# A change to a kernel

A Trainium2 kernel in Tile. Each change is traced through the code before it is run; then its result is given, and at the end why.

## The inputs

From the reference program:

~~~python
D_MODEL = 1024
BATCH = 1
SEQ = 1024
DEPTH = 1
CHUNK = 64
Q_BLOCK = 128
POOL_WINDOWS = (2, 4, 8, 16)
N_POOL_GROUPS = len(POOL_WINDOWS)
POOL_GROUP_DIM = D_MODEL // 8
POOL_DIM = N_POOL_GROUPS * POOL_GROUP_DIM
N_HEADS = 8
HEAD_DIM = D_MODEL // 16
V_HEAD_DIM = 2 * HEAD_DIM
QK_DIM = N_HEADS * 2 * HEAD_DIM
V_DIM = N_HEADS * V_HEAD_DIM
IN_DIM = POOL_DIM + 2 * QK_DIM + V_DIM
D_FF = 4 * D_MODEL
N_BRANCHES = 2
EPS = 1e-6
kernel_name = "hybrid_pool_diffattn_gated_encoder"
_drawn_inputs = setup_inputs
def setup_inputs(seed: int = 0) -> dict:
    key = jax.random.key(seed)
    ks = jax.random.split(key, 20)
    f32 = jnp.float32
    def nrm(k, shape, fan_in):
        return jax.random.normal(k, shape, f32) * (fan_in ** -0.5)
    def gain(k, shape):
        return 1.0 + 0.05 * jax.random.normal(k, shape, f32)
    return {
        "x": jax.random.normal(ks[0], (BATCH, SEQ, D_MODEL), f32),
        "g_mix": gain(ks[1], (DEPTH, D_MODEL)),
        "w_in": nrm(ks[2], (DEPTH, D_MODEL, IN_DIM), D_MODEL),
        "w_pool_grp": nrm(ks[3], (DEPTH, N_POOL_GROUPS, POOL_GROUP_DIM, POOL_GROUP_DIM), POOL_GROUP_DIM),
        "pool_scale": gain(ks[4], (DEPTH, POOL_DIM)),
        "g_q": gain(ks[5], (DEPTH, HEAD_DIM)),
        "g_k": gain(ks[6], (DEPTH, HEAD_DIM)),
        "lambda_qk": 0.1 * jax.random.normal(ks[7], (DEPTH, 4, HEAD_DIM), f32),
        "g_sub": gain(ks[8], (DEPTH, V_HEAD_DIM)),
        "w_branch_pool": nrm(ks[9], (DEPTH, POOL_DIM, D_MODEL), POOL_DIM),
        "w_branch_attn": nrm(ks[10], (DEPTH, V_DIM, D_MODEL), V_DIM),
        "w_gate": nrm(ks[11], (DEPTH, D_MODEL, N_BRANCHES * D_MODEL), D_MODEL),
        "b_gate": 0.01 * jax.random.normal(ks[12], (DEPTH, N_BRANCHES * D_MODEL), f32),
        "w_out": nrm(ks[13], (DEPTH, D_MODEL, D_MODEL), D_MODEL),
        "g_ffn": gain(ks[14], (DEPTH, D_MODEL)),
        "w_up": nrm(ks[15], (DEPTH, D_MODEL, D_FF), D_MODEL),
        "w_down": nrm(ks[16], (DEPTH, D_FF, D_MODEL), D_FF),
    }
def setup_inputs(seed=0):
    import zlib
    import numpy as np
    out = dict(_drawn_inputs(seed))
    spreads = {}
    factors = {'pool_scale': 2.671, 'g_q': 2.828, 'g_k': 2.782, 'g_sub': 2.739, 'b_gate': 8.0}
    for name, (base, spread) in spreads.items():
        noise = np.random.default_rng([zlib.crc32(name.encode()), seed]).standard_normal(out[name].shape)
        drawn = base * np.exp(spread * noise) if base else spread * noise
        out[name] = __import__('jax').numpy.asarray(drawn.astype(out[name].dtype))
    for name, factor in factors.items():
        out[name] = (out[name] * factor).astype(out[name].dtype)
    return out
~~~

## The kernel

This version passes the check below. Parts that the changes do not touch are left out, as marked.

~~~python
from contextlib import ExitStack
import concourse.bass as bass
import concourse.tile as tile
from concourse import mybir
from concourse.masks import make_identity
from concourse._compat import with_exitstack
F32 = mybir.dt.float32
F32R = mybir.dt.float32r
I32 = mybir.dt.int32
AF = mybir.ActivationFunctionType
ALU = mybir.AluOpType
AX = mybir.AxisListType
PSUM = bass.MemoryType.PSUM
DRAM = bass.MemoryType.DRAM
P = 128
S = 1024
D = 1024
NT = S // P
NK = D // P
H = 8
HD = 64
POOLD = 512
WINDOWS = (2, 4, 8, 16)
EPS = 1e-6
MASKED = 1.0e30
BIG = 3.0e38
LAMBDA_INIT = 0.2
N_U, N_W, N_RAW, N_V = 11, 8, 2, 6
N_FW, N_FR, N_FO = 4, 2, 2
N_Q, N_QN = 2, 3
N_Z, N_S, N_T, N_F = 2, 2, 2, 1
N_YU = 5
N_QKVW = 8 * H
START = "x0 g n0 w0 w1 w2u w3u x1 s0p s1 x2 s2p s3 x3"
NX = [-2, -1, 0, 0, 0, 1, 2, 3]
LX = [-2, -2, -2, -2, 0, 0, 1, 1]
FU = 170
N_SC = 8
G_DIST, G_COLS = 1, 2
O = "B1 C2 H7 D4 R8 E5 F6 W-2 A0"
ORDER = [(w[0], int(w[1:])) for w in O.split()]
G_FIRST, G_Z = 13, 13
F_FROM, F_PACE, F_UNITS = 4, 0.5, 34
A_RAW = {
# ... lines 45 to 47 left out
O_TAIL = "a0 70 n0 71 n1 72 n2 40 s0 n3 73 41 s1 42 t0 s2 43 t1 s3"
A_ROOM = {"1": 1, "2": 0, "6": 1, "5": 0, "3": 1, "7": 0, "4": 1}
N_OP, N_E1, N_E2, N_R1, N_R2 = 8, 11, 6, 4, 3
# ... lines 51 to 72 left out
):
# ... lines 74 to 78 left out
    const = ctx.enter_context(tc.tile_pool(name="const", bufs=1))
    dram = ctx.enter_context(tc.tile_pool(name="dram", bufs=1, space=DRAM))
    ops = ctx.enter_context(ExitStack())
    wpool = ops.enter_context(tc.tile_pool(name="wpool", bufs=1))
    mix = ctx.enter_context(ExitStack())
    hp0 = [mix.enter_context(tc.tile_pool(name=f"hp0{i}", bufs=4)) for i in "ab"]
    hp1 = mix.enter_context(tc.tile_pool(name="hp1", bufs=8))
    fwpool = mix.enter_context(tc.tile_pool(name="fwpool", bufs=N_FW))
    rpool = mix.enter_context(tc.tile_pool(name="rpool", bufs=N_RAW))
    fp = mix.enter_context(tc.tile_pool(name="fp", bufs=1))
    attn = mix.enter_context(ExitStack())
    fq = attn.enter_context(tc.tile_pool(name="fq", bufs=1))
    up = attn.enter_context(tc.tile_pool(name="up", bufs=N_U))
    ps_z = mix.enter_context(tc.tile_pool(name="ps_z", bufs=N_Z, space=PSUM))
    ps_f = mix.enter_context(tc.tile_pool(name="ps_f", bufs=N_F, space=PSUM))
    hcount = [0]
    def htile(shape, dt, name, th):
        if th == 0:
            hcount[0] += 1
        return (hp1 if th else hp0[(hcount[0] - 1) // 4 % 2]).tile(shape, dt, tag="H", name=name)
    def ut(shape, dt, name):
        return up.tile(shape, dt, tag="U", name=name)
    def raw(shape, name):
        return rpool.tile(shape, F32, tag="raw", name=name)
    def f(ap):
        return ap.bitcast(F32)
    def split(hi, lo, src, lo_eng=None):
        nc.scalar.copy(hi, src)
        return (lo_eng or nc.vector).tensor_tensor(lo, src, f(hi), op=ALU.subtract)
    def mm3(ps, lhs_hi, lhs_lo, rhs_hi, rhs_lo, first, last, more=False):
        kw = {"skip_group_check": True} if more else {}
        nc.tensor.matmul(ps, lhs_hi, rhs_hi, start=first, stop=False, **kw)
        nc.tensor.matmul(ps, lhs_hi, rhs_lo, start=False, stop=False, **kw)
        return nc.tensor.matmul(ps, lhs_lo, rhs_hi, start=False, stop=last, **kw)
    wcount = [0]
    def wt(shape, name, dt=F32R):
        wcount[0] += 1
        if wcount[0] > N_QKVW and (wcount[0] - N_QKVW - 1) % (N_W + N_FW) >= N_W:
            return fw_tile(shape, name, dt)
        return w_tile(shape, name, (wcount[0] - 1 - (N_QKVW if wcount[0] > N_QKVW else 0)) % (N_W if wcount[0] <= N_QKVW else N_W + N_FW) // 4 % 2, dt)
    def w_tile(shape, name, i, dt=F32R):
        return wpool.tile(shape, dt, tag=f"W{int(i)}", name=name, bufs=N_W // 2)
    def fw_tile(shape, name, dt=F32R):
        return fwpool.tile(shape, dt, tag="fw", name=name)
    def fo_tile(name):
        return fp.tile([P, 528], F32, tag="fo", name=name, bufs=N_FO)
    def fr_tile(shape, name):
        return fp.tile(shape, F32, tag="fr", name=name, bufs=N_FR)
    def fu_tile(name):
        return fq.tile([P, S], F32, tag="fu", name=name)
    def load_cols(src, c0, name, nk=NK):
        rw = raw([P, nk, P], f"r{name}")
        nc.sync.dma_start(rw, src[0 : nk * P, c0 : c0 + P].rearrange("(kk p) c -> p kk c", p=P))
        ws = []
        for j in range(0, nk, 4):
            w = wt([P, 2, 4, P], f"w{name}_{j}")
            split(w[:, 0], w[:, 1], rw[:, j : j + 4, :], nc.gpsimd)
            ws.append(w)
        return ws
    def load_cols2(src, c0, name):
        rw = raw([P, 4, 2 * P], f"r{name}")
        nc.sync.dma_start(rw, src[0 : 4 * P, c0 : c0 + 2 * P].rearrange("(kk p) c -> p kk c", p=P))
        ws = []
        for j in range(2):
            w = wt([P, 2, 4, P], f"w{name}_{j}")
            split(w[:, 0], w[:, 1], rw[:, :, j * P : (j + 1) * P], nc.gpsimd)
            ws.append([w])
        return ws
    def load_rows(src, r0, c0, name, tile_fn):
        rw = raw([P, 2, 512], f"r{name}")
        nc.sync.dma_start(rw, src[r0 : r0 + 2 * P, c0 : c0 + 512].rearrange("(kk p) c -> p kk c", p=P))
        ws = []
        for j in range(2):
            w = tile_fn([P, 2, 512], f"w{name}_{j}")
            split(w[:, 0], w[:, 1], rw[:, j, :], nc.gpsimd)
            ws.append(w)
        return ws
    def proj_T(ps, ws, rhs, th, nk=NK):
        for k in range(nk):
            w = ws[k // 4]
            r_hi, r_lo = rhs(k, th)
            mm3(ps, w[:, 0, k % 4, :], w[:, 1, k % 4, :], r_hi, r_lo, k == 0, k == nk - 1)
        return ps
    def load_split(src, r0, name, tile_fn, scale=None):
        rw = raw([P, S], f"r{name}") if scale is None else wt([P, S], f"r{name}", F32)
        nc.sync.dma_start(rw, src[r0 : r0 + P, :])
# ... lines 165 to 177 left out
    def gate(gts, c):
        for gt, c0, c1 in gts:
            nc.sync.dma_start(gt, g_dram[c * P : (c + 1) * P, c0:c1])
            nc.scalar.activation(gt, gt, AF.Sigmoid, bias=zero)
    def whole(g):
        return [(g, 0, S)], [g[:, 0:512], g[:, 512:S]]
    def pair(t):
        return t[:, 0, :], t[:, 1, :]
    def branch_pool(d, ws, ps_fn):
        m = htile([P, S], F32, f"mp{d}", 1)
        for th in range(2):
            ps = proj_T(ps_fn(f"bp{d}_{th}"), ws, lambda k, th: pair(ypT[k][th]), th, nk=4)
            nc.scalar.copy(m[:, th * 512 : (th + 1) * 512], ps)
        mp.append(m)
    identf = const.tile([P, P], F32, name="identf")
    make_identity(nc, identf)
    mhalf = const.tile([P, NT], F32, name="mhalf")
    nc.gpsimd.memset(mhalf, -0.5)
    ones = const.tile([P, P], F32R, name="ones")
    nc.gpsimd.memset(f(ones), 1.0)
    inv = const.tile([P, 16], F32, name="inv")
    for i in range(16):
        nc.gpsimd.memset(inv[:, i : i + 1], 1.0 / (i + 1))
    cols = const.tile([P, 32], F32, name="cols")
    gs = const.tile([P, 1], F32, name="gs")
    zero = const.tile([P, 1], F32, name="zero")
    y_dram = dram.tile([D, S], F32, name="y_dram")
    r_dram = dram.tile([H, S], F32, name="r_dram")
    p_dram = dram.tile([POOLD, S], F32, name="p_dram")
    g_dram = dram.tile([2 * D, S], F32, name="g_dram")
    yd = dram.tile([S, D], F32, name="yd")
    def rsq(dst, ss, n, c):
        nc.vector.tensor_scalar(dst, ss, c, EPS, op0=ALU.mult, op1=ALU.add)
        nc.gpsimd.tensor_tensor(dst, dst, mhalf[:, :n], op=ALU.pow)
    def norm_transpose(xt, gb, t, dst, hn, small, banks, halves=False):
        th, c0 = t // 4, (t % 4) * P
        ss = small.tile([P, 1], F32, tag="ss", name=f"ss{t}", bufs=2)
        rs = small.tile([P, 1], F32, tag="rs", name=f"rs{t}", bufs=2)
        if halves:
            s1 = small.tile([P, 1], F32, tag="ss1", name=f"ss1{t}")
# ... lines 218 to 227 left out
        for j in range(2):
# ... lines 229 to 231 left out
            ps = trp.tile([P, 512], F32, tag=trtag, name=f"hps{t}_{j}")
# ... lines 233 to 239 left out
    def alloc_T(tile_fn, prefix, th):
        return {
            (kp, th, hl): tile_fn([P, 2, 512], F32R, f"{prefix}{kp}_{th}_{hl}", th)
            for kp in range(NK // 2)
            for hl in range(2)
        }
    def fill_w(src, c0, name):
        ws = []
        for j in range(2):
            rw = fr_tile([P, 4, P], f"fr{name}_{j}")
            nc.sync.dma_start(
                rw, src[j * 512 : (j + 1) * 512, c0 : c0 + P].rearrange("(kk p) c -> p kk c", p=P)
            )
            w = fw_tile([P, 2, 4, P], f"fw{name}_{j}")
            split(w[:, 0], w[:, 1], rw, nc.gpsimd)
            ws.append(w)
        return ws
    nb = [0]
    def spare_bank(name):
        nb[0] += 1
        pool, tag = (ps_f, "f") if nb[0] % 3 == 0 else (ps_z, "z")
        return pool.tile([P, 512], F32, tag=tag, name=name)
    def fill_bank(name):
        return ps_f.tile([P, 512], F32, tag="f", name=name)
    def fill_proj(ws, th, name, bank_fn=fill_bank):
        ps = bank_fn(name)
        for k in range(NK):
            w = ws[k // 4]
            mm3(
                ps, w[:, 0, k % 4, :], w[:, 1, k % 4, :],
                hT[k // 2, th, 0][:, k % 2, :], hT[k // 2, th, 1][:, k % 2, :], k == 0, k == NK - 1,
            )
        return ps
    def pool_group(g):
# ... lines 274 to 277 left out
        wg = fq.tile([P, 2, P], F32R, tag="wg", name=f"wgrp{g}")
        split(wg[:, 0, :], wg[:, 1, :], rg, nc.gpsimd)
        u = fu_tile(f"u{g}")
        for th in range(2):
            ps = fill_proj(ws, th, f"u{g}_{th}")
            nc.scalar.copy(u[:, th * 512 : (th + 1) * 512], ps)
            n0 = 16 * th
            src = u[:, 512 * th - n0 : 512 * (th + 1)]
            n = 512 + n0
            cur, sh = src, 1
            while sh < win:
                nxt = fo_tile(f"sum{g}_{th}_{sh}")
                nc.gpsimd.tensor_copy(nxt[:, 0:sh], cur[:, 0:sh])
                nc.vector.tensor_tensor(nxt[:, sh:n], cur[:, sh:n], cur[:, 0 : n - sh], op=ALU.add)
                cur = nxt
                sh *= 2
            e = 0
            if th == 0:
                e = win - 1
                nc.vector.tensor_tensor(cur[:, 0:e], cur[:, 0:e], inv[:, 0:e], op=ALU.mult)
                nc.vector.tensor_tensor(cur[:, 0:e], cur[:, 0:e], src[:, 0:e], op=ALU.subtract)
            e += n0
            nc.vector.scalar_tensor_tensor(
                cur[:, e:n], cur[:, e:n], 1.0 / win, src[:, e:n], op0=ALU.mult, op1=ALU.subtract
            )
            m = fq.tile([P, 2, 512], F32R, tag="mx", name=f"mix{g}_{th}")
            split(m[:, 0, :], m[:, 1, :], cur[:, n0:n])
            yield
            ps = ps_f.tile([P, 512], F32, tag="f", name=f"yp{g}_{th}")
            mm3(ps, wg[:, 0, :], wg[:, 1, :], m[:, 0, :], m[:, 1, :], True, True)
            yp = fo_tile(f"yps{g}_{th}")
            nc.scalar.activation(yp[:, 0:512], ps, AF.Copy, scale=cols[:, 16 + g : 17 + g])
            nc.scalar.dma_start(p_dram[g * P : (g + 1) * P, th * 512 : (th + 1) * 512], yp[:, 0:512])
    def gate_cols(c):
        ws = fill_w(w_gate, c * P, f"gate{c}")
        for th in range(2):
            ps = fill_proj(ws, th, f"g{c}_{th}", spare_bank if c >= G_Z else fill_bank)
            fo = fo_tile(f"go{c}_{th}")
            nc.scalar.activation(fo[:, 0:512], ps, AF.Identity, bias=cols[:, c : c + 1])
            nc.scalar.dma_start(g_dram[c * P : (c + 1) * P, th * 512 : (th + 1) * 512], fo[:, 0:512])
            yield
    def gates():
        for c in range(2 * NK - 2):
            yield from gate_cols(c)
        for gen in [gate_cols(c) for c in (2 * NK - 2, 2 * NK - 1)] * 2:
            next(gen)
            yield
    def fillers():
        gate_units = gates()
        for _ in range(G_FIRST):
            next(gate_units)
            yield
        for g in range(4):
            for _ in pool_group(g):
                yield
                next(gate_units)
                yield
        for _ in gate_units:
            yield
    with ExitStack() as ph:
        sp = ph.enter_context(tc.tile_pool(name="sp", bufs=1))
        ps_s = ph.enter_context(tc.tile_pool(name="ps_s", bufs=N_S, space=PSUM))
        ps_o = ph.enter_context(tc.tile_pool(name="ps_o", bufs=1, space=PSUM))
        ps_t = ph.enter_context(tc.tile_pool(name="ps_t", bufs=N_T, space=PSUM))
        def s1(shape, dt, name, tag, bufs=1):
            return sp.tile(shape, dt, tag=tag, name=name, bufs=bufs)
        xs = {}
        def utf(shape, name):
            return ut(shape, F32, name)
        def kv_tiles(h):
            K = [ut([P, 2, 512], F32R, f"K{h}_{i}") for i in range(2)]
            V = [ut([P, 4, 2, P], F32R, f"V{h}_{i}") for i in range(2)]
            KV[h] = (K, V)
        def load_x(t):
            xs[t] = ut([P, D], F32, f"x{t}")
            for c in range(0, D, 512 if t == 0 else D):
                e = c + 512 if t == 0 else D
                nc.sync.dma_start(xs[t][:, c:e], x[t * P : (t + 1) * P, c:e])
# ... lines 356 to 358 left out
        def load_w(h, kp, raw_fn=raw):
            rw = raw_fn([P, 2, 384], f"rqkv{h}_{kp}")
            for i in range(2):
                nc.sync.dma_start(
                    rw[:, i, :].rearrange("p (s c) -> p s c", s=3),
                    w_qkv[:, 2 * kp + i, :, h * P : (h + 1) * P],
                )
            raws[h, kp] = rw
        def norm_x(t):
            if t % 4 == 0:
                hT.update(alloc_T(htile, "hT", t // 4))
            if FU >> t & 1:
                hn = fu_tile(f"hn{t}")
            else:
                hn = ut([P, D], F32, f"hn{t}")
            banks = [(ps_t, "tr"), (ps_s, "sc")][: 2 if t < N_SC else 1]
            norm_transpose(xs.pop(t), gmb, t, hT, hn, sp, banks, t == 0)
        def split_w(h, kp, eng):
            rw = raws.pop((h, kp))
            for i in range(2):
                w = wt([P, 2, 384], f"wqkv{h}_{2 * kp + i}")
                split(w[:, 0, :], w[:, 1, :], rw[:, i, :], eng)
                Wh.setdefault(h, []).append(w)
        KV = {}
        hT = {}
# ... lines 384 to 391 left out
                split_w(0, int(w[1]), nc.gpsimd if w[2:] else nc.vector)
            elif w[0] == "g":
                gmb = ut([P, D], F32, "gmb")
                nc.sync.dma_start(gmb, g_mix[0].partition_broadcast(P))
        rows = sp.tile([32, P], F32, name="rows")
        nc.gpsimd.memset(rows, 0.0)
        nc.sync.dma_start(rows[0:16, :], b_gate[0].rearrange("(r p) -> r p", p=P))
        nc.sync.dma_start(rows[16:20, :], pool_scale[0].rearrange("(r p) -> r p", p=P))
        nc.sync.dma_start(rows[20:21, :], g_sub)
        gqk = sp.tile([P, 2, HD], F32, name="gqk")
        nc.sync.dma_start(gqk[:, 0, :], g_q[0].partition_broadcast(P))
        nc.sync.dma_start(gqk[:, 1, :], g_k[0].partition_broadcast(P))
        lqk = s1([P, 4, HD], F32, "lqk", "oq")
        nc.sync.dma_start(lqk, lambda_qk[0].partition_broadcast(P))
        dist = sp.tile([P, S], F32, name="dist")
        def distances():
            di = ut([P, S], I32, "di")
            nc.gpsimd.iota(di, pattern=[[-1, S]], base=S - P, channel_multiplier=1)
            nc.scalar.activation(dist, di, AF.Abs)
            nc.gpsimd.memset(dist[0:64, S - 64 : S], MASKED)
        def columns():
            cols_ps = ps_t.tile([P, 512], F32, tag="tr", name="cols_ps")
            nc.tensor.transpose(cols_ps[:, 0:32], rows, identf[0:32, 0:32])
            nc.vector.tensor_copy(cols, cols_ps[:, 0:32])
            nc.vector.tensor_scalar(gs, cols[:, 20:21], 1.0 - LAMBDA_INIT, None, op0=ALU.mult)
        def small_params():
            nc.vector.scalar_tensor_tensor(
                gg, gqk[:, 0, :], HD ** -0.5, gqk[:, 1, :], op0=ALU.mult, op1=ALU.mult
            )
            nc.vector.tensor_tensor(lp, lqk[:, 0:4:2, :], lqk[:, 1:4:2, :], op=ALU.mult)
            nc.vector.tensor_reduce(ls, lp, axis=AX.X, op=ALU.add)
            nc.scalar.activation(ls, ls, AF.Exp)
            nc.vector.scalar_tensor_tensor(
                nlam, ls[:, 1:2], -LAMBDA_INIT, ls[:, 0:1], op0=ALU.add, op1=ALU.subtract
            )
        gg = sp.tile([P, HD], F32, name="gg")
        lp = sp.tile([P, 2, HD], F32, name="lp")
        ls = sp.tile([P, 2], F32, name="ls")
        nlam = sp.tile([P, 1], F32, name="nlam")
# ... lines 431 to 433 left out
        SS = {}
        gghs = {}
        def head_start(h):
            gghs[h] = sp.tile([P, HD], F32, tag="ggh", name=f"ggh{h}", bufs=2)
            nc.gpsimd.tensor_scalar(gghs[h], gg, -(2.0 ** (h + 1)), None, op0=ALU.mult)
            kv_tiles(h)
            Zs[h] = sp.tile([P, 2, NT], F32, tag="Z", name=f"Z{h}", bufs=2)
            SS[h] = sp.tile([P, NT], F32, tag="SS", name=f"SS{h}", bufs=2)
        def stage_qkv(h, t):
            th, c0 = t // 4, (t % 4) * P
            z = ps_z.tile([P, 512], F32, tag="z", name=f"z{h}_{t}")
            st[h, t] = {"z": z}
            for k in range(NK):
                l_hi = hT[k // 2, th, 0][:, k % 2, c0 : c0 + P]
                l_lo = hT[k // 2, th, 1][:, k % 2, c0 : c0 + P]
                w = Wh[h][k]
                mm3(z[:, 0:384], l_hi, l_lo, w[:, 0, :], w[:, 1, :], k == 0, k == NK - 1)
                yield
        def stage_prep(h, t):
# ... lines 453 to 456 left out
            ms = sp.tile([P, 4], F32, tag="ms", name=f"ms{h}_{t}", bufs=3)
            nc.scalar.activation(sq, z[:, 0:256], AF.Square)
            nc.vector.tensor_reduce(ms, sq.rearrange("p (a b) -> p a b", a=4), axis=AX.X, op=ALU.add)
            rsq(ms, ms, 4, 1.0 / HD)
            split(V[th][:, t % 4, 0, :], V[th][:, t % 4, 1, :], z[:, 256:384])
            qn = s1([P, 4, HD], F32, f"qn{h}_{t}", "qn", N_QN)
            nc.vector.tensor_tensor(
                qn,
                z[:, 0:256].rearrange("p (a b) -> p a b", a=4),
                ms.unsqueeze(2).broadcast_to([P, 4, HD]),
                op=ALU.mult,
            )
            nc.gpsimd.tensor_tensor(
                qn[:, 2:4, :], qn[:, 2:4, :], ggh.unsqueeze(1).broadcast_to([P, 2, HD]), op=ALU.mult
            )
            st[h, t] = {"qn": qn}
            yield
        def stage_qkT(h, t):
            th, c0 = t // 4, (t % 4) * P
            K = KV[h][0][th]
            tr = ps_t.tile([P, 512], F32, tag="tr", name=f"tk{h}_{t}")
# ... lines 478 to 484 left out
            Q = sp.tile([P, 2, 2, 2 * P], F32R, tag="Q", name=f"Q{h}_{t}", bufs=N_Q)
            halves = (slice(0, HD), slice(HD, P))
            c1 = c0 + 2 * P
            for m in range(2):
                own, other = halves[m], halves[1 - m]
                q, k = tr[own, 0 : 2 * P], tr[own, 2 * P : 4 * P]
                k_hi, q_hi = K[own, m, c0:c1], Q[own, m, 0, :]
                nc.scalar.copy(k_hi, k)
                nc.vector.tensor_tensor(K[other, m, c0:c1], k, f(k_hi), op=ALU.subtract)
                nc.scalar.copy(q_hi, q)
                nc.vector.tensor_tensor(Q[other, m, 0, :], q, f(q_hi), op=ALU.subtract)
                nc.vector.tensor_tensor(Q[own, m, 1, :], q, f(q_hi), op=ALU.subtract)
                nc.scalar.copy(Q[other, m, 1, :], q)
            for j in range(2):
                st[h, t + j]["Q"] = Q[:, :, :, j * P : (j + 1) * P]
            yield
        def stage_scores(h, t):
            K, Q = KV[h][0], st[h, t]["Q"]
# ... lines 503 to 508 left out
            nm = sp.tile([P, 2, 2], F32, tag="nm", name=f"nm{h}_{t}", bufs=3)
            Z = Zs[h]
            o0 = S - P - P * t
            for i in range(2):
                last = None
                for c in range(0, n, 512):
                    w = min(512, n - c)
                    sc = ps_s.tile([P, 512], F32, tag="sc", name=f"sc{h}_{t}_{i}_{c}")
# ... lines 517 to 537 left out
            cf = sp.tile([P, 1], F32, tag="cf", name=f"cf{h}_{t}", bufs=3)
# ... lines 539 to 562 left out
        def stage_aT(h, t):
# ... lines 564 to 568 left out
            for j in range((t + 4) // 4):
                nb = min(4, t + 1 - 4 * j)
                ta = ps_t.tile([P, 512], F32, tag="tr", name=f"ta{h}_{t}_{j}")
# ... lines 572 to 581 left out
        def stage_pv(h, p):
            V, views = KV[h][1], ATs.pop((h, p))[0]
            po = ps_o.tile([P, 512], F32, tag="o", name=f"po{h}_{p}")
# ... lines 585 to 602 left out
        def stage_ssq(h, p):
            po, oq, oqs = st.pop((h, p, "o"))
            nc.tensor.matmul(po[:, 256:512], ones, oqs[:, 0, :], start=True, stop=False)
            nc.tensor.matmul(po[:, 256:512], ones, oqs[:, 1, :], start=False, stop=True)
            for i in range(2):
                nc.vector.tensor_tensor_reduce(
                    out=oq[:, i * P : (i + 1) * P], in0=po[:, 256 + i * P : 256 + (i + 1) * P], in1=identf,
                    scale=1.0, scalar=0.0, op0=ALU.mult, op1=ALU.add,
                    accum_out=SS[h][:, 2 * p + i : 2 * p + i + 1],
                )
            yield
        def stage_norm(h):
            rz = sp.tile([P, NT], F32, tag="rz", name=f"rz{h}")
            r = sp.tile([P, NT], F32, tag="r", name=f"r{h}")
# ... lines 617 to 622 left out
            tr = ps_t.tile([P, 512], F32, tag="tr", name=f"trr{h}")
            nc.tensor.transpose(tr[0:NT, 0:P], r, identf)
            rT = sp.tile([NT, P], F32, tag="rT", name=f"rT{h}")
# ... lines 626 to 629 left out
        N = H * NT
        def stage(w, g):
# ... lines 632 to 650 left out
            elif w == "W" and t == 0 and h:
                for kp in range(NK // 2):
                    load_w(h, kp)
                    split_w(h, kp, nc.gpsimd)
        units, made = fillers(), 0
        for g in range(-2, N + 10):
            for t in range(4, NT):
                if LX[t] == g:
                    load_x(t)
            for t in range(1, NT):
                if NX[t] == g:
                    norm_x(t)
# ... lines 663 to 667 left out
            for tok in ORDER:
                if tok not in gens:
                    i = g - tok[1]
                    gens[tok] = stage(tok[0], i) if 0 <= i < N else iter(())
                next(gens[tok], None)
            for gen in gens.values():
                for _ in gen:
                    pass
            while made < F_UNITS and made < (g - F_FROM) * F_PACE:
                next(units)
                made += 1
        for _ in units:
            pass
    def add(eng, out_, a, b):
        eng.tensor_tensor(out_, a, b, op=ALU.add)
    def sub(eng, out_, a, b):
        eng.tensor_tensor(out_, a, b, op=ALU.subtract)
    dve, pool = nc.vector, nc.gpsimd
    vpool = attn.enter_context(tc.tile_pool(name="vpool", bufs=N_V))
    pb = mix.enter_context(tc.tile_pool(name="pb", bufs=5, space=PSUM))
    nbank = [0]
    def vt(shape, dt, name):
        return vpool.tile(shape, dt, tag="V", name=name)
    def bank(name):
        nbank[0] += 1
        i = nbank[0] % 8
        if 1 <= i <= 3:
            return (ps_f if i == 3 else ps_z).tile([P, 512], F32, tag="f" if i == 3 else "z", name=name)
        return pb.tile([P, 512], F32, tag="b", name=name)
    def ypt_tile(shape, dt, name, th):
        return htile(shape, dt, name, 0)
    def yt_tile(d):
        fn = ut if d < N_YU else vt
        return lambda shape, dt, name, th: fn(shape, dt, name)
    def tmp(name):
        nbank[1] += 1
        return fr_tile([P, 512], name) if nbank[1] % 4 in (1, 2) else fo_tile(name)[:, 0:512]
    nbank.append(0)
    ws_bp = {0: load_cols2(w_branch_pool, 0, "bp0")}
    ypT = [load_split(p_dram, g * P, f"ypT{g}", ypt_tile) for g in range(4)]
    mp, yT, ws_ba = [], [], {}
    w_sum = [dram.tile([S // 2, D], F32, name=f"w_sum{i}") for i in range(2)]
    def w_out_sums(d):
        b1, b2 = (vt([P, D], F32, f"wos{d}_{i}") for i in range(2))
        for i, b in enumerate((b1, b2)):
            nc.sync.dma_start(b, w_out[(d + 4 * i) * P : (d + 4 * i + 1) * P, :])
        (b11, b12), (b21, b22) = ((b[:, 0:512], b[:, 512:D]) for b in (b1, b2))
        sub(pool, b11, b12, b11)
        sub(pool, b12, b22, b12)
        sub(pool, b22, b22, b11)
        sub(pool, b21, b21, b22)
        for i, b in enumerate((b1, b2)):
            nc.sync.dma_start(w_sum[i][d * P : (d + 1) * P, :], b)
    for d in range(NK):
# ... lines 722 to 731 left out
        else:
            rb = [tmp(f"rb{d}_{i}") for i in range(2)]
        yT.append(load_split(y_dram, d * P, f"yT{d}", yt_tile(d), (rb, r_dram[d])))
    def half(d, th):
        return mp[d][:, th * 512 : (th + 1) * 512]
    def a_set(j, d):
        t = hp0[A_ROOM[j]].tile([P, 2, 512], F32R, tag="H", name=f"A{j}_{d}")
        a_sets.setdefault(j, []).append(t)
        split(t[:, 0, :], t[:, 1, :], half(*A_RAW[j](d)))
    a_sets = {}
    for d in range(NK):
        if d + 2 < NK:
            ws_ba[d + 2] = load_cols(w_branch_attn, (d + 2) * P, f"ba{d + 2}")
        ws = ws_ba.pop(d)
        gp = [tmp(f"gp{d}_{th}") for th in range(2)]
        gate([(gp[0], 0, 512), (gp[1], 512, S)], d)
        for th in range(2):
            nc.vector.tensor_tensor(half(d, th), half(d, th), gp[th], op=ALU.mult)
        ga = fu_tile(f"ga{d}") if d % 2 else ut([P, S], F32, f"ga{d}")
        gate(whole(ga)[0], NK + d)
        for th in range(2):
            hs = slice(th * 512, (th + 1) * 512)
            ps = proj_T(bank(f"ba{d}_{th}"), ws, lambda k, th: pair(yT[k][th]), th)
            mg = tmp(f"mg{d}_{th}")
            nc.vector.tensor_tensor(mg, ps, ga[:, hs], op=ALU.mult)
            add(pool, half(d, th), mg, half(d, th))
            if th == 0:
                a_set("1" if d < 4 else "2", d % 4)
        if d >= 4:
            e = d - 4
            add(dve, half(e, 1), half(e, 1), half(d, 1))
            sub(dve, half(e, 0), half(e, 1), half(e, 0))
            sub(dve, half(d, 0), half(d, 0), half(e, 0))
    attn.close()
    def pool_of(stack, name, bufs, space=None, side=None):
        kw = {} if space is None else {"space": space}
        return stack.enter_context(
            tc.tile_pool(name=name, bufs=bufs, reuse_waits="tile", side=side, **kw)
        )
    hs = ctx.enter_context(ExitStack())
    norms = ExitStack()
    nb_pool = pool_of(hs, "nb", 4, side="right")
    pr1 = pool_of(hs, "pr1", N_R1, side="right")
    pr2 = [pool_of(hs, "pr20", 1, side="right")]
    nt = pool_of(norms, "nt", 1, side="right")
    py = [pool_of(norms, f"py{i}", 1, side="right") for i in range(4)]
    Bq = {
        q: tuple(nb_pool.tile([P, 4, 512], F32R, tag="h", name=f"B{q}{i}") for i in "hl")
        for q in ("11", "21")
    }
    gfb = nt.tile([P, D], F32, name="gfb")
    nc.sync.dma_start(gfb, g_ffn[0].partition_broadcast(P))
    y = {}
    W_SRC = {
        "1": (w_out, 0, 0), "2": (w_out, 4, 0), "6": (w_sum[1], 0, 1), "5": (w_sum[0], 0, 0),
        "3": (w_out, 4, 1), "7": (w_sum[0], 0, 1), "4": (w_sum[1], 0, 0),
    }
    def w_set(j):
        src, d0, dh = W_SRC[j]
        room = fw_tile if j in "67" else lambda shape, name: w_tile(shape, name, j not in "23")
        ws = []
        for d in (0, 2):
            ws += load_rows(src, (d0 + d) * P, dh * 512, f"o{j}_{d}", room)
        return ws
    def o_product(ps, j, t, ws):
        c0 = t * P
        for d in range(4):
            a = a_sets[j][d]
            mm3(
                ps, a[:, 0, c0 : c0 + P], a[:, 1, c0 : c0 + P], ws[d][:, 0, :], ws[d][:, 1, :],
                j not in "6534" and d == 0, d == 3, j in "6534",
            )
    def x_rows(dst, t, dh):
        nc.sync.dma_start(dst, x[t * P : (t + 1) * P, dh * 512 : (dh + 1) * 512])
    def y_done(src, t, dh):
        nc.sync.dma_start(yd[t * P : (t + 1) * P, dh * 512 : (dh + 1) * 512], src)
    def b_split(q, c0, src, eng):
        hi, lo = Bq[q]
        return split(hi[:, :, c0 : c0 + P], lo[:, :, c0 : c0 + P], src, eng)
    scaled = {}
    def norm_scale(t, src, sq):
        ss = const.tile([P, 2], F32, tag="nss", name=f"nss{t}", bufs=2)
        rs = const.tile([P, 1], F32, tag="nrs", name=f"nrs{t}", bufs=2)
        yn = y[t]
        for j in range(2):
            nc.scalar.activation(sq, src[j], AF.Square, accum_out=ss[:, j : j + 1])
        nc.vector.tensor_scalar(rs, ss[:, 0:1], ss[:, 1:2], 1.0 / D, op0=ALU.add, op1=ALU.mult)
        rsq(rs, rs, 1, 1.0)
        for j in range(2):
            scaled[t] = nc.scalar.activation(yn[:, j * 512 : (j + 1) * 512], src[j], AF.Copy, scale=rs)
        for j in range(2):
            js = slice(j * 512, (j + 1) * 512)
            nc.vector.tensor_tensor(yn[:, js], yn[:, js], gfb[:, js], op=ALU.mult)
    def norm_turn(t, bank_fn):
        yn = y[t]
        ps = [bank_fn(j, f"hb{t}_{j}") for j in range(2)]
        for j, b in enumerate(ps):
            for i in range(4):
                k = 4 * j + i
                nc.tensor.transpose(b[:, i * P : (i + 1) * P], yn[:, k * P : (k + 1) * P], identf)
        return [b.rearrange("p (a b) -> p a b", a=4) for b in ps]
    nd = dram.tile([2, 4, P, 4, P], F32, name="nd")
    def first_half(t):
        b11, b21 = norm_turn(t, lambda j, name: o_bank(name, 2 * (t % 2) + j))
        b_split("11", t * P, b11, dve)
        b_split("21", t * P, b21, dve)
        r11, d21 = (tmp(f"{n}_{t}").rearrange("p (a b) -> p a b", a=4) for n in ("r11", "d21"))
        nc.scalar.copy(r11, b11)
        sub(dve, d21, b21, r11)
        nc.sync.dma_start(nd[0, t], r11)
        nc.sync.dma_start(nd[1, t], d21)
    def o_bank(name, i):
        p, tag = ((ps_z, "z"), (ps_z, "z"), (ps_f, "f"), (pb, "b"))[i]
        return p.tile([P, 512], F32, tag=tag, name=name)
    kept_b = {}
    def second_scale(t):
        y[t] = py[t % 4].tile([P, D], F32, tag="y", name=f"y{t}")
        norm_scale(t, [half(t - 4, 0), half(t, 0)], y[t][:, 0:512])
    def second_turn(t, b):
        kept_b[t] = y[t].rearrange("p (q a b) -> p q a b", q=2, a=4)
        for j in range(2):
            nc.scalar.copy(kept_b[t][:, j], b[j])
    ws = {j: w_set(j) for j in "12"}
    X = [o_bank(f"oX{t}", t) for t in range(4)]
    for t in range(4):
        y[t] = py[t].tile([P, D], F32, tag="y", name=f"y{t}")
        nc.sync.dma_start(y[t], x[t * P : (t + 1) * P, :])
        o_product(X[t], "1", t, ws["1"])
        add(dve, y[t][:, 0:512], X[t], y[t][:, 0:512])
    ws["6"] = w_set("6")
    for d in range(4):
        a_set("6", d)
    for t in range(4):
        ps = pb.tile([P, 512], F32, tag="b", name=f"oY{t}")
        o_product(ps, "2", t, ws["2"])
        add(dve, y[t][:, 0:512], ps, y[t][:, 0:512])
        y_done(y[t][:, 0:512], t, 0)
    ws["5"] = w_set("5")
    for d in range(4):
        a_set("5", d)
        sub(dve, half(d, 1), half(d + 4, 1), half(d, 0))
    def keep_sum(t, dh):
        k = half(t + 4 * dh, 0)
        xr = tmp(f"xr{t}_{dh}")
        x_rows(xr, 4 + t, dh)
        add(dve, k, X[t], xr)
    for t in range(4):
        o_product(X[t], "6", t, ws["6"])
# ... lines 880 to 890 left out
    for t in range(4):
        o_product(X[t], "3", t, ws["3"])
        add(dve, y[t][:, 512:D], X[t], y[t][:, 512:D])
        y_done(y[t][:, 512:D], t, 1)
        norm_scale(t, [y[t][:, 0:512], y[t][:, 512:D]], tmp(f"nsq{t}"))
    Y = {}
    for step in O_TAIL.split():
        t = int(step[1])
        if step[0] == "7":
            Y[t] = pb.tile([P, 512], F32, tag="b", name=f"oZ{t}")
            o_product(Y[t], "7", t, ws["7"])
            k = half(t + 4, 0)
            add(dve, k, Y[t], k)
            y_done(k, 4 + t, 1)
        elif step[0] == "a":
# ... lines 906 to 912 left out
            second_turn(4 + t, norm_turn(4 + t, lambda j, name: o_bank(name, 2 * (t % 2) + j)))
        else:
            o_product(Y[t], "4", t, ws["4"])
            k = half(t, 0)
            add(dve, k, Y[t], k)
            y_done(k, 4 + t, 0)
    mix.close()
    hpT = {q: pool_of(hs, f"hp{q}", 2) for q in ("T2", "T1", "T3", "22")}
    hpT["T4"] = pool_of(hs, "hpT4", 2)
    e1 = pool_of(hs, "e1", N_E1 - 2)
    es = pool_of(hs, "es", 2)
    mlp_ps = ctx.enter_context(ExitStack())
    bm = pool_of(mlp_ps, "bm", 1, PSUM)
    bx = pool_of(mlp_ps, "bx", 1, PSUM)
    def ev(name, shape=(P, 512)):
        return e1.tile(list(shape), F32, tag="ev", name=name)
    for q in ("T2", "T1", "T3", "22", "T4"):
        Bq[q] = tuple(hpT[q].tile([P, 4, 512], F32R, tag="h", name=f"B{q}{i}") for i in "hl")
    T1s, T2_made = {}, {}
    def second_half(t, after=None):
        c0 = (t - 4) * P
        if after is not None:
            with tc.issue_after(after.ins):
                second_turn(t, norm_turn(t, lambda j, name: bm.tile([P, 512], F32, tag="ZW"[j], name=name)))
        t1, t2 = (ev(f"{n}_{t}", (P, 4, P)) for n in ("t1", "t2"))
        T1s[t] = t1
        nc.sync.dma_start(t1, nd[0, t - 4])
        sub(dve, t1, kept_b[t][:, 0], t1)
        sub(dve, t2, kept_b[t][:, 1], t1)
        T2_made[t] = b_split("T2", c0, t2, dve)
    def combine(q):
        for t in range(4, NT):
            c0 = (t - 4) * P
            t3, b22 = kept_b[t][:, 0], kept_b[t][:, 1]
            if q == "T1":
                b_split(q, c0, T1s[t], dve)
            elif q == "T3":
                sub(dve, t3, b22, t3)
                b_split(q, c0, t3, dve)
            elif q == "22":
                b_split(q, c0, b22, dve)
            else:
                nc.sync.dma_start(b22, nd[1, t - 4])
                sub(dve, b22, b22, t3)
                b_split(q, c0, b22, dve)
    NP = w_up.shape[1] // 256
    U_NAMES = ("11", "12", "22", "S1", "S2", "S3", "S4")
    ud = {
        (n, q): dram.tile([P, 2, 512], F32, name=f"ud{n}_{q}") for n in U_NAMES for q in range(NP // 2)
    }
    SIDES = {
        "1": ("11", "11"), "2": ("12", "21"), "3": ("S4", "22"), "4": ("22", "T4"),
        "5": ("S1", "T1"), "6": ("S2", "T2"), "7": ("S3", "T3"),
    }
    ADDS = "673"
    made = {}
    def u_product(ps, j, a):
        hi, lo = Bq[SIDES[j][1]]
        for k in range(4):
            made[j] = mm3(
                ps, a[:, 0, k, :], a[:, 1, k, :], hi[:, k, :], lo[:, k, :],
                j not in ADDS and k == 0, k == 3, j in ADDS,
            )
    def a_op(p, name, src, eng):
        a = w_tile([P, 2, 4, P], f"A{name}_{p}", name not in ("11", "12"))
        split(a[:, 0], a[:, 1], src, eng)
        return a
    def up_pair(p):
        cols_p = w_up[:, p * 2 * P : (p + 1) * 2 * P].rearrange("(kk p) (i c) -> i p kk c", p=P, i=2)
        def load(i, pool_):
            r = pool_.tile([P, NK, P], F32, tag="rw", name=f"wu{p}_{i}")
            nc.sync.dma_start(r, cols_p[i])
            return {f"{i + 1}{j + 1}": r[:, 4 * j : 4 * j + 4, :] for j in range(2)}
        A = load(0, pr1)
        X = bx.tile([P, 512], F32, tag="X", name=f"X{p}", bufs=4)
        Y = (bm if p % 2 else bx).tile([P, 512], F32, tag="Y", name=f"Y{p}")
        u_product(X, "1", a_op(p, "11", A["11"], dve))
        x1 = ev(f"x1_{p}")
        nc.scalar.copy(x1, X)
        u_product(Y, "2", a_op(p, "12", A["12"], dve))
        C = {}
        def finish(q, ps, part):
            r = ev(f"u{q}_{p}")
            add(dve, r, ps, part)
            nc.scalar.activation(r, r, AF.Relu)
            nc.scalar.activation(r, r, AF.Square)
            C[q] = r
        def store(name, src, queue=nc.sync):
            queue.dma_start(ud[name, p // 2][:, p % 2, :], src)
        finish("11", Y, x1)
        store("11", C["11"], nc.scalar)
        yield
        A.update(load(1, pr2[p % 3 > 0]))
        yield
        S1, S2, S3, S4 = (
            (e2[1] if p % 3 and p != 1 else e2[0] if i > 2 else es).tile(
# ... lines 1009 to 1011 left out
        )
        add(dve, S1, A["21"], A["22"])
        sub(dve, S2, S1, A["11"])
        u_product(X, "6", a_op(p, "S2", S2, dve))
        U2 = ev(f"U2_{p}")
        nc.scalar.copy(U2, X)
        zp, zt, zb = (bx, "X", 4) if p % 2 else (bm, "Z", 1)
        Z = zp.tile([P, 512], F32, tag=zt, name=f"Z{p}", bufs=zb)
        u_product(Z, "5", a_op(p, "S1", S1, dve))
        z5 = ev(f"z5_{p}")
        nc.scalar.copy(z5, Z)
        sub(dve, S3, A["11"], A["21"])
        u_product(X, "7", a_op(p, "S3", S3, dve))
        U3 = ev(f"U3_{p}")
        nc.scalar.copy(U3, X)
        finish("22", X, z5)
        store("22", C["22"], nc.scalar)
        W = bm.tile([P, 512], F32, tag="W", name=f"W{p}")
        u_product(W, "4", a_op(p, "22", A["22"], dve))
        finish("21", W, U3)
        store("12", C["21"], nc.scalar)
        sub(dve, S4, A["12"], S2)
        u_product(Z, "3", a_op(p, "S4", S4, dve))
        finish("12", Z, U2)
        s1 = ev(f"us1_{p}")
        add(dve, s1, C["12"], C["22"])
        store("S1", s1)
        s2 = ev(f"us2_{p}")
        sub(dve, s2, s1, C["11"])
        store("S2", s2)
        s3 = ev(f"us3_{p}")
        sub(dve, s3, C["11"], C["12"])
        store("S3", s3)
        s4 = ev(f"us4_{p}")
        sub(dve, s4, C["21"], s2)
        store("S4", s4)
    pairs = [up_pair(p) for p in range(NP)]
    now = tc.cur_priority + 100
    marks = []
    prio, tc.cur_priority = tc.cur_priority, now
    for p in (0, 0, 1):
        next(pairs[p])
        marks.append(dict(made))
    now, tc.cur_priority = tc.cur_priority, prio
    second_half(4)
    second_half(5)
    second_half(6, marks[0]["1"])
    second_half(7, marks[2]["1"])
    tc.cur_priority = now
    AHEAD = 4
    for p, q in enumerate(("T1", "T3", "22", "T4")):
        if p > 1:
            next(pairs[p])
        if q == "T3":
            body = tc.cur_priority
        with ExitStack() as later:
            if p:
                later.enter_context(tc.issue_after(scaled[NT - 1].ins))
            if q == "T4":
                later.enter_context(tc.issue_after(T2_made[NT - 1].ins))
            combine(q)
    norms.close()
    e2 = [pool_of(hs, "e20", 2, side="right")]
    pr2.append(pool_of(hs, "pr21", N_R2 - 1, side="right"))
    e2.append(pool_of(hs, "e21", N_E2 - 2, side="right"))
    now, tc.cur_priority = tc.cur_priority, body
    for _ in pairs[0]:
        pass
    tc.cur_priority = now
    for p in range(NP):
        if p == NP - 1:
            last_pair = tc.cur_priority
        if p + 1 < NP:
            if p + 1 >= AHEAD:
                next(pairs[p + 1])
            next(pairs[p + 1])
        for _ in pairs[p]:
            pass
    hs.close()
    ops.close()
    mlp_ps.close()
    purs = [pool_of(ctx, "pur0", 2, side="right")]
    prws = [pool_of(ctx, "prw0", 2, side="right")]
    puo = pool_of(ctx, "puo", 8, side="right")
    purs.append(pool_of(ctx, "pur1", 2, side="right"))
    prws.append(pool_of(ctx, "prw1", 4, side="right"))
    nraw = [0, 0]
    pwo = pool_of(ctx, "pwo", 8)
    pd = pool_of(ctx, "pd", 1)
    bd = pool_of(ctx, "bd", 1, PSUM)
    wd = w_down.rearrange("(q i ab p) c -> ab p q i c", i=2, ab=2, p=P)
    NQ = NP // 2
    T1s, T2s = {}, {}
    def kept(tag, q):
        return pd.tile([P, 2, 512], F32, tag=tag, name=f"{tag}_{q}", bufs=NQ)
    def keep(name):
        return pd.tile([P, 512], F32, tag="kp", name=name, bufs=12)
    def quarter(j, q, ab, dh):
        nraw[1] += j not in "1t"
        first = q % 4 < 2 if j == "1" else j != "t" and nraw[1] % 3 == 0
        r = prws[0 if first else 1].tile([P, 2, 512], F32, tag="rw", name=f"wd{j}_{q}_{ab}{dh}")
        nc.sync.dma_start(r, wd[ab, :, q, :, dh * 512 : (dh + 1) * 512])
        return r
    def second(j, q):
        if j == "1":
            b11[q] = quarter(j, q, 0, 0)
            return b11[q]
        if j == "5":
            return T1s[q]
# ... lines 1121 to 1124 left out
        if j == "6":
            b22 = quarter(j, q, 1, 1)
            T2s[q] = kept("T2", q)
            sub(dve, T2s[q], b22, T1s[q])
            return T2s[q]
        if j == "7":
            b22, b12 = quarter(j, q, 1, 1), quarter(j, q, 0, 1)
            sub(dve, b22, b22, b12)
            return b22
        b21 = quarter(j, q, 1, 0)
        sub(dve, b21, b21, T2s[q])
        return b21
    b11 = {}
    def t1_made(q):
        b12 = quarter("t", q, 0, 1)
        T1s[q] = kept("T1", q)
        sub(dve, T1s[q], b12, b11.pop(q))
    def operands(j, q):
        nraw[0] += 1
        ur = purs[nraw[0] > 2 and nraw[0] % 2].tile([P, 2, 512], F32, tag="ur", name=f"ur{j}_{q}")
        nc.sync.dma_start(ur, ud[SIDES[j][0], q])
        out_ = []
        for n, src, pool_ in (("u", ur, puo), ("w", second(j, q), pwo)):
            hi, lo = (pool_.tile([P, 2, 512], F32R, tag="op", name=f"{n}{j}_{q}{x}") for x in "hl")
            split(hi, lo, src, dve)
            out_ += [hi, lo]
        return out_
    def d_step(banks, j, q, ops, ts):
        uh, ul, wh, wl = ops
        for i in range(2):
            for t in ts:
                c = slice(t * P, (t + 1) * P)
                mm3(
                    banks[t], uh[:, i, c], ul[:, i, c], wh[:, i, :], wl[:, i, :],
                    j not in ADDS and q == 0 and i == 0, q == NQ - 1 and i == 1, j in ADDS,
                )
# ... lines 1161 to 1173 left out
    def residual(name, t, dh):
        r = pd.tile([P, 512], F32, tag="yr", name=f"{name}{t}{dh}", bufs=3)
        nc.sync.dma_start(r, yd[t * P : (t + 1) * P, dh * 512 : (dh + 1) * 512])
        return r
    def with_residual(banks, name, th, dh):
        got = []
        for t in range(4):
            k = keep(f"{name}{t}")
            add(dve, k, banks[t], residual(name, 4 * th + t, dh))
            got.append(k)
        return got
    def finish_out(banks, parts, th, dh):
        for t in range(4):
            add(dve, parts[t], banks[t], parts[t])
            r0 = (4 * th + t) * P
            nc.sync.dma_start(out[r0 : r0 + P, dh * 512 : (dh + 1) * 512], parts[t])
    def four(tag):
        return [bd.tile([P, 512], F32, tag=tag, name=f"D{tag}{t}", bufs=4) for t in range(4)]
    now, tc.cur_priority = tc.cur_priority, last_pair
    early = {q: operands("1", q) for q in range(3)}
    tc.cur_priority = now
    DX = four("a")
    d_product(DX, "1", early=early)
    x1 = with_residual(DX, "x1y", 0, 0)
    DY = four("b")
# ... lines 1199 to 1202 left out
    DZ = four("b")
# ... lines 1204 to 1210 left out
    DV = four("a")
    d_product(DV, "4", True)
    finish_out(DV, U3, 1, 0)
_INS = [
# ... lines 1215 to 1217 left out
_OUTS = [((1, 1024, 1024), "float32")]
def kernel(**inputs):
# ... lines 1220 to 1226 left out
    for name in _INS:
        a = _np.ascontiguousarray(inputs[name])
        arrays[f"in_{name}_dram"] = a
        args.append(nc.dram_tensor(f"in_{name}_dram", a.shape, _mybir.dt.from_np(a.dtype), kind="ExternalInput").ap())
    for i, (shape, dtype) in enumerate(_OUTS):
        dt = _mybir.dt.from_np(_np.dtype(dtype))
        args.append(nc.dram_tensor(f"out_{i}_dram", shape, dt, kind="ExternalOutput").ap())
# ... lines 1234 to 1239 left out
~~~

## The check

Each version is built for the chip and then run in the instruction-level simulator with its race detector on. The run must end, and the outputs must be finite and agree with the reference within bounds. A version can fail by a data race, a semaphore race, a deadlock, NaN or inf, wrong values, a read of memory that it has not written, or a refusal by the build. The simulator fills memory that was never written with NaN and refuses most reads of bytes that still belong to an earlier tile. Tile gives a tile its slot at its first write; tiles of one tag take their slots in the order in which the code first writes them, while other ready work may be reordered; a deadlock over slots is found when the kernel is built.

## Change 1, to the kernel above

~~~diff
--- before.py
+++ after.py
@@ -774,6 +774,7 @@
     pr1 = pool_of(hs, "pr1", N_R1, side="right")
     pr2 = [pool_of(hs, "pr20", 1, side="right")]
     nt = pool_of(norms, "nt", 1, side="right")
+    pt1 = pool_of(norms, "pt1", 3, side="right")
     py = [pool_of(norms, f"py{i}", 1, side="right") for i in range(4)]
     Bq = {
         q: tuple(nb_pool.tile([P, 4, 512], F32R, tag="h", name=f"B{q}{i}") for i in "hl")
@@ -830,15 +831,21 @@
                 k = 4 * j + i
                 nc.tensor.transpose(b[:, i * P : (i + 1) * P], yn[:, k * P : (k + 1) * P], identf)
         return [b.rearrange("p (a b) -> p a b", a=4) for b in ps]
+    r11 = {}
     nd = dram.tile([2, 4, P, 4, P], F32, name="nd")
     def first_half(t):
         b11, b21 = norm_turn(t, lambda j, name: o_bank(name, 2 * (t % 2) + j))
         b_split("11", t * P, b11, dve)
         b_split("21", t * P, b21, dve)
-        r11, d21 = (tmp(f"{n}_{t}").rearrange("p (a b) -> p a b", a=4) for n in ("r11", "d21"))
-        nc.scalar.copy(r11, b11)
-        sub(dve, d21, b21, r11)
-        nc.sync.dma_start(nd[0, t], r11)
+        d21 = tmp(f"d21_{t}").rearrange("p (a b) -> p a b", a=4)
+        if t < 3:
+            r11[t] = pt1.tile([P, 4, P], F32, tag="t1", name=f"r11_{t}")
+        else:
+            r11[t] = tmp(f"r11_{t}").rearrange("p (a b) -> p a b", a=4)
+        nc.scalar.copy(r11[t], b11)
+        sub(dve, d21, b21, r11[t])
+        if t == 3:
+            nc.sync.dma_start(nd[0, t], r11[t])
         nc.sync.dma_start(nd[1, t], d21)
     def o_bank(name, i):
         p, tag = ((ps_z, "z"), (ps_z, "z"), (ps_f, "f"), (pb, "b"))[i]
@@ -919,13 +926,13 @@
     mix.close()
     hpT = {q: pool_of(hs, f"hp{q}", 2) for q in ("T2", "T1", "T3", "22")}
     hpT["T4"] = pool_of(hs, "hpT4", 2)
-    e1 = pool_of(hs, "e1", N_E1 - 2)
+    e1 = pool_of(hs, "e1", N_E1 - 5)
     es = pool_of(hs, "es", 2)
     mlp_ps = ctx.enter_context(ExitStack())
     bm = pool_of(mlp_ps, "bm", 1, PSUM)
     bx = pool_of(mlp_ps, "bx", 1, PSUM)
     def ev(name, shape=(P, 512)):
-        return e1.tile(list(shape), F32, tag="ev", name=name)
+        return (eu[0] if name[:2] == "us" else e1).tile(list(shape), F32, tag="ev", name=name)
     for q in ("T2", "T1", "T3", "22", "T4"):
         Bq[q] = tuple(hpT[q].tile([P, 4, 512], F32R, tag="h", name=f"B{q}{i}") for i in "hl")
     T1s, T2_made = {}, {}
@@ -934,9 +941,13 @@
         if after is not None:
             with tc.issue_after(after.ins):
                 second_turn(t, norm_turn(t, lambda j, name: bm.tile([P, 512], F32, tag="ZW"[j], name=name)))
-        t1, t2 = (ev(f"{n}_{t}", (P, 4, P)) for n in ("t1", "t2"))
+        if t < NT - 1:
+            t1 = r11[t - 4]
+        else:
+            t1 = ev(f"t1_{t}", (P, 4, P))
+            nc.sync.dma_start(t1, nd[0, t - 4])
+        t2 = ev(f"t2_{t}", (P, 4, P))
         T1s[t] = t1
-        nc.sync.dma_start(t1, nd[0, t - 4])
         sub(dve, t1, kept_b[t][:, 0], t1)
         sub(dve, t2, kept_b[t][:, 1], t1)
         T2_made[t] = b_split("T2", c0, t2, dve)
@@ -1071,6 +1082,7 @@
                 later.enter_context(tc.issue_after(T2_made[NT - 1].ins))
             combine(q)
     norms.close()
+    eu = [pool_of(hs, "eu", 3, side="right")]
     e2 = [pool_of(hs, "e20", 2, side="right")]
     pr2.append(pool_of(hs, "pr21", N_R2 - 1, side="right"))
     e2.append(pool_of(hs, "e21", N_E2 - 2, side="right"))
~~~

### Trace

**Step 1. The hunks in order.**
- Hunk 1: new SBUF pool `pt1`, 3 slots, right side, in `norms`, between `nt` and `py`.
- Hunk 2: `r11` becomes a dictionary. `first_half(0..2)` writes `r11[t]` into `pt1`, and t=3 uses `tmp`. Only `nd[0, 3]` is still stored, and the `tmp` count shifts.
- Hunk 3: pool `e1` goes from N_E1 - 2 = 9 slots to N_E1 - 5 = 6. `ev` sends names beginning "us" to `eu[0]`.
- Hunk 4: `second_half(4..6)` takes `t1 = r11[t - 4]`. Only t=7 loads `nd[0, 3]`.
- Hunk 5: pool `eu`, 3 slots, right side, opened after `norms.close()`.

**Step 2. Space while `mix` is open (bytes per partition).** Left side:
- const, printed tiles, padded to 32 B: 1440
- wpool, 8×4096: 32768
- hp0, 32768, and hp1, 32768
- fwpool, 4×4096: 16384
- rpool, 2×4096: 8192
- fp, 2×2112 + 2×2048: 8320

The left sum is 132640. Right side: nb 4×8192 = 32768, pr1 3×4096 = 12288, pr20 4096, nt 4096, pt1 3×2048 = 6144, py 4×4096 = 16384, sum 75776. The total is 208416. The Trainium skill's page on SBUF gives about 208 KiB usable, so about 4,400 remain on the printed tiles.

**Step 3. Space after `mix.close()`.** Left: const 1440 + wpool 32768 + hpT 10×8192 = 81920 + e1 6×2048 = 12288 + es 4096 = 132512. Right stays at 75776 until `norms.close()`, for 208288. The later right side is nb 32768 + pr1 12288 + pr20 4096 + eu 6144 + e20 4096 + pr21 8192 + e21 8192 = 75776, the same again. Here es and e2 tiles are taken as 2048 B, since their shape line is left out. No overflow shows.

**Step 4. Are the bytes of `r11[0..2]` alive and written when read?** The writer is `nc.scalar.copy(r11[t], b11)`, a legal PSUM read with an SBUF fp32 write. The readers are `sub(dve, d21, b21, r11[t])`, then `sub(dve, t1, kept_b[t][:, 0], t1)` in place, then the `t2` subtraction and `b_split("T1", ...)` in `combine("T1")`. `combine("T1")` is traced before `norms.close()`. There are three tiles on three slots, so nothing rotates. The calls to `first_half` sit in lines 906 to 912, left out; the passing version's `nd` loads need all four t, and the new dictionary needs the same calls.

**Step 5. Does dropping the `nd[0, 0..2]` stores starve a reader?** The only printed reader of `nd[0, ...]` is in `second_half`, now only for t=7, that is `nd[0, 3]`. It is written under `if t == 3`. `nd[1, t]` is still stored for every t and read in `combine("T4")`.

**Step 6. The `tmp` shift.** Four calls over t=0..3 become one, one, one and two. For t=3 `d21` is requested first but `r11[3]` is written first. If both fell on one tag, two slots (N_FR = N_FO = 2) hold both. Their readers are a subtraction and a DMA store, neither of which needs a further `tmp`. No cycle is seen there.

**Step 7. Is `eu` defined before its first use?** "us" names occur only after the second `yield` of `up_pair`. Before `norms.close()`, pair 0 has been advanced twice and pairs 1, 2, 3 once, so all are suspended at or before that point. `u11_`, `u22_` and the like do not start with "us". Inside `eu`, us1, us2, us3 fill three slots and us4 needs a fourth. us1 is free once `store("S1", s1)` and the us2 subtraction are done, neither of which waits on us4. That rotation runs.

**Step 8. Does `e1` with 6 slots still suffice? Early phase.** Code order of first writes is x1_0, u11_0, x1_1, u11_1, t2_4, t2_5, t2_6, t1_7, t2_7, then x1_2, u11_2, x1_3, u11_3 (from `if p > 1: next(pairs[p])`, p=2, 3). x1_p dies at `finish("11", Y, x1)`. Each t2 dies at its split into T2, and t1_7 dies in `combine("T1")`. At t2_7 the live set is u11_0, u11_1, t1_7, and perhaps earlier t2 tiles that drain. That fits.

**Step 9. How long does u11_p live?** `C["11"]` is read by `sub(dve, s2, s1, C["11"])` and `sub(dve, s3, C["11"], C["12"])`, both near the end of the pair's body. When pair 0's body is traced, u11_0, u11_1, u11_2 and u11_3 have all been written and none has reached its last reader. Four of six slots are therefore held.

**Step 10. Pair 0's body, slot by slot.**
- `U2 = ev(...)`, `nc.scalar.copy(U2, X)`: fifth slot. Its last reader is `finish("12", Z, U2)`.
- `z5 = ev(...)`, `nc.scalar.copy(z5, Z)`: sixth slot. Its reader is `finish("22", X, z5)`.
- `U3 = ev(...)`, `nc.scalar.copy(U3, X)`: needs a seventh slot.

Can one of the six be released first? z5 is released by `add(dve, r, ps, part)` with `r = ev("u22_0")`. That add writes a new tile of the same tag, which comes after U3_0 in order and needs a slot itself. U2 waits for u12_0, later still. u11_0 waits for us2 and us3, which need `C["12"]` and `C["22"]`. u11_1..3 wait for their own bodies, which come after pair 0's `e1` tiles. None is free without U3_0 first.

**Step 11. Could priority rescue it?** `tc.cur_priority = body` gives pair 0's body an earlier priority than pairs 2 and 3. Yet tiles of one tag get their first writes in the order of the code, and u11_2 and u11_3 precede U2_0 there. The priority change does not remove them from the held set.

**Step 12. Check of the count against the passing constant.** With 9 slots, u11_0..3, U2, z5, U3 and u22 make 8, so it fits. Later u11_0..3, u21, u12, us2 and us3 make 8, with us1 a ninth until it is stored. The new split moves the us tiles out, lowering the second peak to 6, but the first peak contains no us tile and stays at 8. Later pairs hold fewer u11 (two at p=3 and beyond), but pair 0 is met first.

**Step 13. Weighing.** The moved r11 reads, `nd`, `eu` and space close on the printed lines. The `e1` shortage at U3_0 holds on every schedule that keeps tag order: six tiles wait for readers placed behind a seventh. It involves no omitted line, since the left-out part of `up_pair` only builds S1 to S4 from `e2` and `es`. The forecast is a slot deadlock, found when the kernel is built.

Verdict before the run: it deadlocks (chance of passing: 4 in 100).

### Result

The version deadlocked.

~~~text
DeadlockException: Deadlock detected!
Tile wu6_1_11173 (needed by I-11174, InstDMACopy from kernel.py::995) is waiting for a slot of tag 'rw' of pool 'pr20' (bufs=1); all of that tag's slots are held by wu3_1_10693.
Tile U3_0_10512 (needed by I-10513, InstTensorCopy from kernel.py::1037) is waiting for a slot of tag 'ev' of pool 'e1' (bufs=6); all of that tag's slots are held by U2_0_10476, u11_0_10217, u11_1_10260, u11_2_10367, u11_3_10416, z5_0_10494.
Tile wu5_1_11013 (needed by I-11014, InstDMACopy from kernel.py::995) is waiting for a slot of tag 'rw' of pool 'pr21' (bufs=2); all of that tag's slots are held by wu2_1_10574, wu4_1_10853.
Tile Z1_10599 (needed by I-10603, InstMatmult from kernel.py::110) is waiting for a slot of tag 'X' of pool 'bx' (bufs=4); all of that tag's slots are held by X0_10183, X1_10226, X2_10333, X3_10382.
Tile W1_10640 (needed by I-10644, InstMatmult from kernel.py::110) is waiting for a slot of tag 'W' of pool 'bm' (bufs=1); all of that tag's slots are held by W0_10519.
Tile AS2_2_10701 (needed by I-10702, InstTensorCopy from kernel.py::106) is waiting for a slot of tag 'W1' of pool 'wpool' (bufs=4); all of that tag's slots are held by A22_1_10641, AS1_1_10600, AS3_1_10618, AS4_1_10662.
Tile wu8_0_11452 (needed by I-11453, InstDMACopy from kernel.py::995) is waiting for a slot of tag 'rw' of pool 'pr1' (bufs=4); all of that tag's slots are held by wu4_0_10812, wu5_0_10972, wu6_0_11132, wu7_0_11292.
Tile s1_4_11015 (needed by I-11019, InstTensorTensor from kernel.py::682) is waiting for a slot of tag 'sm' of pool 'e21' (bufs=4); all of that tag's slots are held by s1_2_10695, s2_2_10696, s3_2_10697, s4_2_10698.
Tile A11_7_11296 (needed by I-11297, InstTensorCopy from kernel.py::106) is waiting for a slot of tag 'W0' of pool 'wpool' (bufs=4); all of that tag's slots are held by A11_4_10816, A11_5_10976, A11_6_11136, A12_6_11153.
[cut]
~~~

## Trying a fix

Step 10 found this fault. In the cut message, the line of U3_0 names its six holders in e1 (bufs=6): u11_0, u11_1, u11_2, u11_3, U2_0 and z5_0. The release of each needs a write behind U3_0.

~~~diff
--- before.py
+++ after.py
@@ -933,5 +933,6 @@
     bx = pool_of(mlp_ps, "bx", 1, PSUM)
     def ev(name, shape=(P, 512)):
-        return (eu[0] if name[:2] == "us" else e1).tile(list(shape), F32, tag="ev", name=name)
+        late = name[:2] in ("us", "U2", "U3") or name[:3] == "u12"
+        return (eu[0] if late else e1).tile(list(shape), F32, tag="ev", name=name)
     for q in ("T2", "T1", "T3", "22", "T4"):
         Bq[q] = tuple(hpT[q].tile([P, 4, 512], F32R, tag="h", name=f"B{q}{i}") for i in "hl")
~~~

In pair 0, e1 holds four u11 tiles plus z5 and u22, then u22 and u21: six. eu holds U2 and U3, then u12, us1 and us2, then u12, us2 and us3: three. Later pairs hold fewer u11. No pool grows. The new risk is U2_0 waiting for gfb or an r11 tile, whose bytes eu takes; their last readers do not need pair 0's body. A fault hidden behind the deadlock remains possible. Chance of passing: 85 in 100.

The patched version passed the check.

The run confirms that the deadlock is gone; the patched version was not run on a chip. The patch cures the fault and keeps every pool's size. It gives up some freedom: `U2_0` and `U3_0` now wait for bytes of the closed `norms` pools. The forecast's statement about the last readers of those bytes rests partly on left-out lines, since the call of `second_scale` is not printed.

## Why change 1 failed

The code and the stated check decide it: tiles of one tag take slots in code order, and a slot is free only after its tile's last access, which for the six holders here is a read. Before the change, nine shared slots covered the eight tiles live when `u22_0` is written. Moving the `us` tiles to `eu` relieved nothing at that point, because none of them is live yet.

On a chip. The build stops while the instructions are being ordered, so no program exists and nothing reaches a chip.

The trace in hindsight. The forecast was right, by the real cause. Steps 9 and 10 decided it, and the patched version, which changes only the pool that some names use, passed.

False steps:
- Step 2, "pr1 3×4096 = 12288": `N_R1` is 4, so 16384. The right side is 79872, the total 212512, and about 300 bytes remain.
- Step 3, "208288": 212384, by the same slip.
- Step 6, "Four calls over t=0..3": eight calls became five.
- Step 12, "lowering the second peak to 6": the set it names falls to 6, but `us1` reads `C["22"]` while `u11_0..3`, `u21` and `u12` live, so that stretch still needs 7 in `e1`.
- Step 12, "two at p=3 and beyond": the last pair holds only its own.

The message's `e21 (bufs=4)` agrees with step 3's slot count. Steps 3 and 4 leaned on left-out lines for `e2` shapes and the `first_half` calls.

To carry over. When a change takes slots from a tag, count at every new tile of that tag the earlier tiles whose last access cannot run before it, including those that advanced generators still hold. Moving some names to another pool takes their own tiles off that count only at the moments when those names are live.
